# HGRN2 heads: decay factors built by in-place doubling with block products instead of log-sum matmuls and exponentials

A Trainium2 kernel in Tile, reviewed for correctness before it was run.

## The reference

~~~python
import jax, jax.numpy as jnp
from jax import lax
import numpy as np
D_MODEL = 1024
BATCH = 1
SEQ = 256
DEPTH = 2
N_MIXERS = 2
N_FOX = (DEPTH + 1) // 2
N_HGRN = DEPTH // 2
FOX_HEADS = 16
FOX_HEAD_DIM = D_MODEL // FOX_HEADS
FOX_BLOCK_Q = 128
HGRN_EXPAND = 128
HGRN_HEADS = D_MODEL // HGRN_EXPAND
HGRN_CHUNK = 64
D_FF = ((8 * D_MODEL // 3 + 127) // 128) * 128
N_SUB = 3
EPS = 1e-6
kernel_name = "fox_hgrn2_macaron_adaln_hybrid"
def _normal(k, shape, scale):
    return jax.random.normal(k, shape, jnp.float32) * scale
def setup_inputs(seed: int = 0) -> dict:
    key = jax.random.key(seed)
    ks = jax.random.split(key, 16)
    D, F = D_MODEL, D_FF
    return {
        "x": _normal(ks[0], (BATCH, SEQ, D), 1.0),
        "c": _normal(ks[1], (BATCH, D), 1.0),
        "ada_w": _normal(ks[2], (DEPTH, D, N_SUB * 3 * D), D ** -0.5),
        "ada_b": _normal(ks[3], (DEPTH, N_SUB * 3 * D), 0.02),
        "norm_g": 1.0 + _normal(ks[4], (DEPTH, N_SUB, D), 0.02),
        "ffn_w_up": _normal(ks[5], (DEPTH, 2, D, 2 * F), D ** -0.5),
        "ffn_w_down": _normal(ks[6], (DEPTH, 2, F, D), F ** -0.5),
        "fox_w_in": _normal(ks[7], (N_FOX, D, 4 * D + FOX_HEADS), D ** -0.5),
        "fox_b_f": 2.0 + _normal(ks[8], (N_FOX, FOX_HEADS), 0.5),
        "fox_w_out": _normal(ks[9], (N_FOX, D, D), D ** -0.5),
        "hgrn_w_in": _normal(ks[10], (N_HGRN, D, 4 * D), D ** -0.5),
        "hgrn_norm_g": 1.0 + _normal(ks[11], (N_HGRN, D), 0.02),
        "hgrn_w_out": _normal(ks[12], (N_HGRN, D, D), D ** -0.5),
        "hgrn_lb_logits": _normal(ks[13], (DEPTH, D), 0.5),
        "final_norm_g": 1.0 + _normal(ks[14], (D,), 0.02),
    }
def rms_norm(x, g):
    xf = x.astype(jnp.float32)
    y = xf * lax.rsqrt(jnp.mean(xf * xf, axis=-1, keepdims=True) + EPS)
    return (y * g.astype(jnp.float32)).astype(x.dtype)
def swiglu(h, w_up, w_down):
    a, b = jnp.split(h @ w_up, 2, axis=-1)
    return (jax.nn.silu(a) * b) @ w_down
def fox_attention(h, w_in, b_f, w_out):
    B, S, D = h.shape
    H, Dh, BQ = FOX_HEADS, FOX_HEAD_DIM, FOX_BLOCK_Q
    proj = h @ w_in
    heads = lambda t: t.reshape(B, S, H, Dh).transpose(0, 2, 1, 3)
    q = heads(proj[..., 0:D])
    k = heads(proj[..., D:2 * D])
    v = heads(proj[..., 2 * D:3 * D])
    g = proj[..., 3 * D:4 * D]
    logf = jax.nn.log_sigmoid((proj[..., 4 * D:] + b_f).astype(jnp.float32))
    cum = jnp.cumsum(logf, axis=1).transpose(0, 2, 1)
    nb = S // BQ
    q_blocks = q.reshape(B, H, nb, BQ, Dh).transpose(2, 0, 1, 3, 4)
    c_blocks = cum.reshape(B, H, nb, BQ).transpose(2, 0, 1, 3)
    k_pos = jnp.arange(S)
    scale = Dh ** -0.5
    def block(args):
        qb, cb, start = args
        s = (jnp.einsum('bhqd,bhkd->bhqk', qb, k).astype(jnp.float32) * scale
             + cb[..., None] - cum[:, :, None, :])
        q_pos = start + jnp.arange(BQ)
        s = jnp.where(k_pos[None, :] <= q_pos[:, None], s, -jnp.inf)
        p = jax.nn.softmax(s, axis=-1)
        return jnp.einsum('bhqk,bhkd->bhqd', p.astype(v.dtype), v)
    o = lax.map(block, (q_blocks, c_blocks, jnp.arange(nb) * BQ))
    o = o.transpose(1, 0, 3, 2, 4).reshape(B, S, D)
    o = o * jax.nn.sigmoid(g)
    return o @ w_out
def hgrn2(h, w_in, lb, g_norm, w_out):
    B, S, D = h.shape
    H, K, C = HGRN_HEADS, HGRN_EXPAND, HGRN_CHUNK
    nc = S // C
    proj = (h @ w_in).astype(jnp.float32)
    q = proj[..., 0:D]
    f = lb + (1.0 - lb) * jax.nn.sigmoid(proj[..., D:2 * D])
    v = jax.nn.silu(proj[..., 2 * D:3 * D])
    g = proj[..., 3 * D:4 * D]
    logf = jnp.log(f)
    k = 1.0 - f
    to_chunks = lambda t: t.reshape(B, nc, C, H, K).transpose(1, 0, 3, 2, 4)
    tri = jnp.tril(jnp.ones((C, C), dtype=bool))
    def step(state, inp):
        qc, kc, vc, gc = inp
        G = jnp.cumsum(gc, axis=2)
        o_inter = jnp.einsum('bhtk,bhkv->bhtv', qc * jnp.exp(G), state)
        diff = G[:, :, :, None, :] - G[:, :, None, :, :]
        decay = jnp.exp(jnp.where(tri[:, :, None], diff, -jnp.inf))
        A = jnp.einsum('bhtk,bhsk,bhtsk->bhts', qc, kc, decay)
        o_intra = jnp.einsum('bhts,bhsv->bhtv', A, vc)
        G_last = G[:, :, -1, :]
        state = (jnp.exp(G_last)[..., None] * state
                 + jnp.einsum('bhsk,bhsv->bhkv', kc * jnp.exp(G_last[:, :, None, :] - G), vc))
        return state, o_inter + o_intra
    state0 = jnp.zeros((B, H, K, K), jnp.float32)
    _, o = lax.scan(step, state0, (to_chunks(q), to_chunks(k), to_chunks(v), to_chunks(logf)))
    o = o.transpose(1, 0, 3, 2, 4)
    o = o * lax.rsqrt(jnp.mean(o * o, axis=-1, keepdims=True) + EPS)
    o = o * g_norm.astype(jnp.float32).reshape(H, K)
    o = o.reshape(B, S, D) * jax.nn.silu(g)
    return o.astype(h.dtype) @ w_out
def reference(x, c, ada_w, ada_b, norm_g, ffn_w_up, ffn_w_down, fox_w_in, fox_b_f,
              fox_w_out, hgrn_w_in, hgrn_norm_g, hgrn_w_out, hgrn_lb_logits, final_norm_g):
    B, S, D = x.shape
    cond = jax.nn.silu(c)
    sm = jax.nn.softmax(hgrn_lb_logits.astype(jnp.float32), axis=0)
    lower_bounds = jnp.cumsum(sm, axis=0) - sm[0]
    for i in range(DEPTH):
        mod = (cond @ ada_w[i] + ada_b[i]).reshape(B, N_SUB, 3, 1, D)
        h = rms_norm(x, norm_g[i, 0]) * (1.0 + mod[:, 0, 1]) + mod[:, 0, 0]
        x = x + 0.5 * mod[:, 0, 2] * swiglu(h, ffn_w_up[i, 0], ffn_w_down[i, 0])
        h = rms_norm(x, norm_g[i, 1]) * (1.0 + mod[:, 1, 1]) + mod[:, 1, 0]
        j = i // N_MIXERS
        if i % N_MIXERS == 0:
            y = fox_attention(h, fox_w_in[j], fox_b_f[j], fox_w_out[j])
        else:
            y = hgrn2(h, hgrn_w_in[j], lower_bounds[i], hgrn_norm_g[j], hgrn_w_out[j])
        x = x + mod[:, 1, 2] * y
        h = rms_norm(x, norm_g[i, 2]) * (1.0 + mod[:, 2, 1]) + mod[:, 2, 0]
        x = x + 0.5 * mod[:, 2, 2] * swiglu(h, ffn_w_up[i, 1], ffn_w_down[i, 1])
    return rms_norm(x, final_norm_g)
_drawn_inputs = setup_inputs
def setup_inputs(seed=0):
    import zlib
    import numpy as np
    out = dict(_drawn_inputs(seed))
    spreads = {}
    factors = {}
    for name, (base, spread) in spreads.items():
        noise = np.random.default_rng([zlib.crc32(name.encode()), seed]).standard_normal(out[name].shape)
        drawn = base * np.exp(spread * noise) if base else spread * noise
        out[name] = __import__('jax').numpy.asarray(drawn.astype(out[name].dtype))
    for name, factor in factors.items():
        out[name] = (out[name] * factor).astype(out[name].dtype)
    return out
~~~

## The kernel before

This version passed the check below.

Parts that the change does not touch are left out, as marked.

~~~python
import math
from contextlib import ExitStack
import numpy as np
import concourse.bacc as bacc
import concourse.bass as bass
import concourse.tile as tile
from concourse import mybir
from concourse.bass_utils import run_bass_kernel_spmd
F32 = mybir.dt.float32
F32R = mybir.dt.float32r
BF16 = mybir.dt.bfloat16
I32 = mybir.dt.int32
AF = mybir.ActivationFunctionType
ALU = mybir.AluOpType
AX = mybir.AxisListType
P = 128
S = 256
D = 1024
KC = D // P
FF = 2816
NF = FF // P
NSUB = 3
EPS = 1e-6
FH, FD = 16, 64
HH = 8
LEV = [64, 32, 16, 8, 4, 2, 1]
NEG = -1e30
TM = (len(LEV) - 1) * P
RAW_BUFS = 8
SPLIT_AHEAD = 2
SUM_LAG = 30
FOLD = (5, 4)
H_LAG = 0
HEAD = 7
QW = 128
NPE = 0
DEEP = 3
HG_LAG = (4, 7, 14, 12, 12)
FOX_LAG = (24, 6)
HG_ORDER = [("hgq", 0), ("hgv", 0), ("hgq", 1), ("hgv", 1), ("hgq", 2), ("hgq", 3),
            ("hgg", 0), ("hgg", 1), ("hgg", 2), ("hgg", 3)]
FOX_ORDER = [("foxv", 0), ("foxv", 1), ("foxqk", 0), ("foxqk", 1), ("foxqk", 2), ("foxqk", 3),
             ("foxg", 2), ("foxg", 3)]
SIDE = (3, 3)
E_POLL = 1
CUM_LAG = (20, 8)
NORM_LAG = (4, 5)
Y_LAG = 9
QUOTA = (24, 24, 34, 38)
ADA_HEAD = 5
ADA_TAIL = 6
HS = S + 2
def shape_constants():
    i = np.arange(P)
    ident = np.eye(P, dtype=np.float32)
    causal = np.where(i[None, :] > i[:, None], np.float32(NEG), np.float32(0)).astype(np.float32)
    lcross = (i[:, None] > i[None, :]).astype(np.float32)
    rcross = (i[:, None] >= i[None, :]).astype(np.float32)
    tl, tr = [], []
    masks = np.zeros((P, len(LEV), P), np.int32)
    for li, b in enumerate(LEV):
        T = np.zeros((P, P), np.float32)
        for t in range(P):
            g0 = t // (2 * b) * (2 * b)
            mid = g0 + b
            if t >= mid:
                T[mid:t + 1, t] = 1
            else:
                T[t + 1:mid, t] = 1
        tl.append(T)
        tr.append(T[::-1, ::-1][:, i ^ b])
        masks[:, li] = i[:, None] // b == i[None, :] // b
    sel4 = np.zeros((P, 4), np.float32)
    sel1 = np.zeros((P, 1), np.float32)
    for j in range(4):
        sel4[32 * j, j] = 1
        sel1[32 * j, 0] = 1
    selq = np.zeros((P, 16), np.float32)
    for h in range(16):
        selq[h, h] = -1
        selq[64 + h, h] = -1
    consts = np.concatenate([ident, causal, sel4, selq, sel1], axis=1)
    tmat = np.concatenate([lcross] + tl[:-2] + [rcross] + tr[:-2], axis=1)
    return (np.ascontiguousarray(consts), np.ascontiguousarray(tmat),
            np.ascontiguousarray(masks.reshape(P, -1)))
def flip(x):
    return np.ascontiguousarray(np.concatenate([x[:, :P], x[:, :P - 1:-1]], axis=1))
def pair(b, stride):
    return [[stride, 2], [2 * b, P // (2 * b)], [1, b]]
def pick(x, *dims):
    return bass.AP(x.tensor, x.offset, [list(x.ap[0])] + list(dims))
class Trunk:
    def __init__(self, ctx, tc, a, out, subs, final):
# ... lines 94 to 99 left out
        pool = lambda n, b, **k: ctx.enter_context(tc.tile_pool(name=n, bufs=b, **k))
        self.cp = pool("const", 1)
        self.rawp = pool("raw", RAW_BUFS)
        self.wp = pool("wh", SPLIT_AHEAD + 1)
        self.wk = pool("work", 2)
        self.mm = pool("mm", 3, space=bass.MemoryType.PSUM)
        self.aux = pool("aux", 5, space=bass.MemoryType.PSUM)
# ... lines 107 to 111 left out
    def bank(self, name):
        return self.aux.tile([P, 512], F32, tag="aux", name=name)
    def acc(self, name):
        return self.mm.tile([P, 512], F32, tag="mm", name=name)
    def w(self, name):
        return self.wk.tile([P, S], F32, tag="w", name=name, bufs=8)
    def side(self, key, gen, urgent=False):
        self.done.discard(key)
        if urgent:
            self.active.append([self.now, key, gen, True])
        else:
            self.waiting.append((key, gen))
    def advance(self, task):
        try:
# ... lines 126 to 130 left out
    def refill(self):
        while self.waiting and sum(not t[3] for t in self.active) < self.max_active:
            key, gen = self.waiting.pop(0)
            self.active.append([self.now, key, gen, False])
    def tick(self, n=1):
        for _ in range(n):
# ... lines 137 to 156 left out
    def plan(self):
        items = []
        subs = self.subs
        def ada(n, parts):
            l, s = divmod(n, NSUB)
            return [("ada", (l, s, part, k)) for part in parts for k in range(KC)]
# ... lines 163 to 267 left out
    def emit_raw(self):
# ... lines 269 to 271 left out
        t = self.rawp.tile([P, 1024], F32, tag="raw", name=f"raw{i}_{half}")
# ... lines 273 to 305 left out
    def split_gen(self, i):
# ... lines 307 to 316 left out
        if kind == "foxf":
            raw = self.take_raw()
            wf = []
            for tag in ("wh", "wl"):
                t = self.wp.tile([P, 2048], F32R, tag=tag, name=f"{tag}{i}")
# ... lines 322 to 329 left out
        if kind == "upk":
            wh, wl = [self.wp.tile([P, 2048], F32R, tag=t, name=f"{t}{i}")[:, :2 * HEAD * QW]
# ... lines 332 to 345 left out
        t = self.wp.tile([P, 2048], F32R, tag="wh", name=f"wh{i}")
        wh = t[:, :k * c].rearrange("p (k c) -> p k c", c=c)
        tl = self.wp.tile([P, 2048], F32R, tag="wl", name=f"wl{i}")
# ... lines 349 to 379 left out
    def ada_step(self, p, raw):
        nc = self.nc
        l, s, part, k = p
        if k == 0:
            self.ada_acc = self.wk.tile([P, D], F32, tag="adaacc", name=f"adaacc{l}{s}{part}", bufs=1)
# ... lines 385 to 389 left out
    def ada_chunk(self, p):
# ... lines 391 to 393 left out
        ac = self.wk.tile([P, 512], F32, tag="mx", name=f"adc{q}", bufs=6).rearrange("p (j c) -> p j c", j=2)
# ... lines 395 to 430 left out
    def ada_finish(self, l, s, part, total):
# ... lines 432 to 439 left out
        tr = self.wk.tile([P, S], F32, tag="adatr", name="adatr", bufs=1)
        nc.vector.transpose(tr, ps[:, :S])
        mod = self.wk.tile([P, 8], F32, tag=f"mod{part}", name=f"mod{l}{s}{part}", bufs=3)
# ... lines 443 to 445 left out
    def mod(self, l, s, what):
        if (l, s, what) not in self.mods:
            self.drain({("ada", l, s, ("shift", "gs", "gate").index(what))})
        return self.mods[(l, s, what)]
    def set_mods(self, l, s, part, mod):
# ... lines 451 to 453 left out
        elif part == 1:
            gs = self.wk.tile([P, 8], F32, tag="gs", name=f"gs{l}{s}", bufs=3)
# ... lines 456 to 462 left out
    def setup(self):
        nc, cp, a = self.nc, self.cp, self.a
        big = cp.tile([P, 11264], F32, tag="big", name="startbig")
        xt = [big[:, t * D:(t + 1) * D] for t in range(2)]
        xs = [big[:, (2 + t) * D:(3 + t) * D] for t in range(2)]
        xn = big[:, 4 * D:6 * D].rearrange("p (k c) -> p k c", c=S)
        abr = big[:72, 7296:7552].rearrange("p (l c) -> p l c", l=2)
        rows = big[:80, 7552:7680]
        crow = big[:8, 7680:7808]
        self.ident = cp.tile([P, P], F32, name="ident")
        cst = cp.tile([P, 149], F32, name="cst")
        warm = self.w("warm")
        nc.gpsimd.memset(warm[:, 0:1], 0.0)
        nc.scalar.activation(warm[:, 1:2], warm[:, 0:1], AF.Silu)
        nc.sync.dma_start(crow, a["c"].rearrange("b (r p) -> (b r) p", p=P))
        nc.sync.dma_start(self.ident, a["consts"][:, 0:P])
        self.mods = {}
        self.plan()
        r = lambda t: t.rearrange("(r p) -> r p", p=P)
        small = [(xt[0], a["x"][0, 0:P, :]),
                 (xt[1], a["x"][0, P:2 * P, :]),
# ... lines 484 to 487 left out
                 (rows[72:80, :], r(a["final_norm_g"])),
                 (cst, a["consts"][:, P:])]
        for dst, src in small[:2]:
            nc.sync.dma_start(dst, src)
        small = small[2:]
        while len(self.raw_queue) < RAW_BUFS:
            self.emit_raw()
            for dst, src in small[:2]:
                nc.sync.dma_start(dst, src)
            small = small[2:]
        self.ones = cp.tile([P, P], F32, name="ones")
        nc.vector.memset(self.ones, 1.0)
        self.sel4 = cst[:, 128:132]
        self.selq = cst[:, 132:148]
        self.sel1 = cst[:, 148:149]
        self.mhalf = cp.tile([P, 2], F32, name="mhalf")
        nc.gpsimd.memset(self.mhalf, -0.5)
        self.tm = cp.tile([P, TM], F32R, name="tm")
        self.identb = cp.tile([P, P], BF16, name="identb")
        self.maskb = cp.tile([P, P], BF16, name="maskb")
        self.hbuf = [cp.tile([P, KC, 2 * HS], F32R, name=f"hbuf{i}") for i in range(2)]
        self.bf = cp.tile([P, 1], F32, name="bf")
        self.lmask = cp.tile([P, len(LEV), P], I32, name="lmask")
        pv = self.bank("pv")
        nc.tensor.transpose(pv[:, :8], crow, self.ident[:8, :8])
        self.cond = cp.tile([P, 8], F32, name="cond")
        nc.scalar.activation(self.cond, pv[:, :8], AF.Silu)
        self.x = cp.tile([P, KC, S], F32, name="x")
        self.sq = None
        self.fold = None
        self.closing = False
        self.head_acc = {}
        ms = self.wk.tile([P, 2], F32, tag="rstd", name="rstd")
        for t in range(2):
            nc.scalar.activation(xs[t], xt[t], AF.Square, accum_out=ms[:, t:t + 1])
        nc.vector.tensor_scalar(ms, ms, 1.0 / D, EPS, ALU.mult, ALU.add)
        self.last_pow = nc.gpsimd.tensor_tensor(ms, ms, self.mhalf, ALU.pow).ins
        self.load_x(xt, self.x)
        for t in range(2):
            nc.vector.tensor_scalar(xs[t], xt[t], ms[:, t:t + 1], None, ALU.mult)
        pr = self.bank("pr")
        nc.tensor.transpose(pr[:, :80], rows, self.ident[:80, :80])
        self.vec = cp.tile([P, 80], F32, name="vec")
        nc.vector.tensor_copy(self.vec, pr[:, :80])
        pa = self.bank("pa")
        for l in range(2):
            nc.tensor.transpose(pa[:, l * 72:(l + 1) * 72], abr[:, l, :], self.ident[:72, :72])
        self.adab = cp.tile([P, 144], F32, name="adab")
        nc.vector.tensor_copy(self.adab, pa[:, :144])
        self.head_mod = cp.tile([P, 2, KC], F32, name="headmod")
        self.load_x(xs, xn)
        self.pf = [self.acc("pf") for _ in range(3)] + [self.bank("pf") for _ in range(HEAD - 3)]
        self.pf = [self.halves(p) for p in self.pf]
        l, s = divmod(self.subs[0], NSUB)
        n = QW // P
        cur = []
        for q in range(D // QW):
# ... lines 545 to 547 left out
            for k in range(q * n, (q + 1) * n):
                u = self.w("u")
                nc.scalar.activation(u, xn[:, k, :], AF.Identity, scale=self.head_mod[:, 1, k:k + 1],
                                     bias=self.head_mod[:, 0, k:k + 1])
                h = self.hbuf[0][:, k, :]
                v0 = nc.scalar.copy(h[:, :S], u)
                v1 = nc.vector.tensor_tensor(h[:, HS:HS + S], u, h[:, :S].bitcast(F32), ALU.subtract)
                self.last_shift = (v0.ins, v1.ins)
            for t in cur:
                self.head_products(*t)
            wh, wl = self.weights("upk")
            cur = [(q * n + i, wh[:, i], wl[:, i]) for i in range(n)]
        for t in cur:
            self.head_products(*t)
        with self.tc.issue_after(self.last_pow):
            for o in (0, 64):
                nc.gpsimd.memset(self.bf[o:o + 64, :], 0.0)
                nc.gpsimd.dma_start(self.bf[o:o + FH, :], a["fox_b_f"].rearrange("l h -> h l"))
        nc.vector.tensor_copy(self.tm[:, 0:1], self.hbuf[0][:, KC - 1, 0:1])
        nc.vector.tensor_copy(self.lmask[:, 0, 0:1], self.hbuf[0][:, KC - 1, 0:1].bitcast(I32))
        nc.gpsimd.dma_start(self.tm, a["tmat"][:, :TM])
        tm1 = self.wk.tile([P, D], F32R, tag="wide", name="tm1", bufs=1)
        nc.vector.tensor_copy(tm1[:, 0:1], self.hbuf[0][:, KC - 1, 0:1])
        nc.gpsimd.dma_start(tm1[:, :TM], a["tmat"][:, TM:])
        self.hg_tm = [self.tm, tm1]
        nc.gpsimd.dma_start(self.lmask, a["lmask"].rearrange("p (l c) -> p l c", c=P))
        with self.tc.issue_after(self.last_shift[1]):
            nc.vector.tensor_copy(self.identb, self.ident)
            nc.vector.tensor_copy(self.maskb, cst[:, 0:P])
    def load_x(self, src, dst):
        nc = self.nc
        for k in range(0, KC, 2):
            px = self.bank("px")
            for i in range(4):
                nc.tensor.transpose(px[:, i * P:(i + 1) * P], src[i % 2][:, (k + i // 2) * P:(k + i // 2 + 1) * P],
                                    self.ident)
            nc.scalar.copy(dst[:, k:k + 2, :].rearrange("p k c -> p (k c)"), px)
    def head_products(self, k, wh, wl):
        for b in range(HEAD):
            for c in range(2):
                o = (c * HEAD + b) * P
                self.mm3(self.pf[b][c], wh[:, o:o + P], wl[:, o:o + P], self.hbuf[0][:, k, :],
                         k == 0 and c == 0, k == KC - 1)
    def lb_setup(self):
        nc, cp = self.nc, self.cp
        lg = self.vec[:, 56:72].rearrange("p (l k) -> p l k", k=8)
        mx = cp.tile([P, 8], F32, name="lbmx")
        with self.tc.issue_after(self.last_shift[1]):
            nc.vector.tensor_tensor(mx, lg[:, 0], lg[:, 1], ALU.max)
        e = cp.tile([P, 2, 8], F32, name="lbe")
        for l in range(2):
            nc.vector.tensor_tensor(e[:, l], lg[:, l], mx, ALU.subtract)
        nc.scalar.activation(e, e, AF.Exp)
        sm = cp.tile([P, 8], F32, name="lbsm")
        nc.vector.tensor_tensor(sm, e[:, 0], e[:, 1], ALU.add)
        nc.vector.reciprocal(sm, sm)
        self.lb = cp.tile([P, 8], F32, name="lb")
        for l in range(2):
            nc.vector.tensor_tensor(e[:, l], e[:, l], sm, ALU.mult)
        nc.vector.tensor_tensor(self.lb, e[:, 0], e[:, 1], ALU.add)
        nc.vector.tensor_tensor(self.lb, self.lb, e[:, 0], ALU.subtract)
        self.oml = cp.tile([P, 8], F32, name="oml")
        nc.vector.tensor_scalar(self.oml, self.lb, -1.0, 1.0, ALU.mult, ALU.add)
        self.ghalf = cp.tile([P, 8], F32, name="ghalf")
        nc.vector.tensor_scalar(self.ghalf, self.vec[:, 48:56], 0.5, None, ALU.mult)
    def x_ready(self, k):
        nc = self.nc
        if self.fold:
# ... lines 616 to 618 left out
            nc.vector.scalar_tensor_tensor(u[:, HS:HS + S], self.x[:, k, :], gs, u[:, :S].bitcast(F32),
                                           ALU.mult, ALU.subtract)
        if self.closing:
            self.side(("y", k), self.y_task(k), True)
        if k == 0:
            self.sq = self.wk.tile([P, S], F32, tag="sqacc", name="sqacc", bufs=1)
# ... lines 625 to 632 left out
    def rstd(self):
# ... lines 634 to 639 left out
        r = self.wk.tile([P, 2], F32, tag="rstd", name="rstd")
# ... lines 641 to 643 left out
    def spread(self, r):
        nc = self.nc
        rp = self.bank("rb")
        for t in range(2):
            dg = self.wk.tile([P, P], F32, tag="diag", name="diag")
            nc.vector.tensor_scalar(dg, self.ident, r[:, t:t + 1], None, ALU.mult)
            nc.tensor.matmul(rp[:, t * P:(t + 1) * P], self.ones, dg, start=(t == 0), stop=True, skip_group_check=True)
        rb = self.wk.tile([P, S], F32, tag="rbs", name="rbs", bufs=1)
# ... lines 652 to 714 left out
    def unfold(self, ps):
        nc = self.nc
        t = [self.w("fold") for _ in range(2)]
        sw = self.wk.tile([P, 2], F32, tag="sw", name="sw", bufs=4)
# ... lines 719 to 768 left out
    def ffn(self, n):
        nc = self.nc
        l, s = divmod(n, NSUB)
        gx = self.cp.tile([P, NF, 512], F32R, tag="big", name=f"gx{l}{s}")
        def use(j, ps, sw=None):
            sa = self.w("sa")
            g = self.w("g")
# ... lines 776 to 829 left out
    def fox(self, n):
        nc, wk = self.nc, self.wk
        big = self.cp.tile([P, 11264], F32, tag="big", name="foxbig")
        self.max_active = SIDE[0]
        v = big[:, 0:2048].rearrange("p (t c) -> p t c", t=2)
        sg = big[:, 2048:4096].rearrange("p (k c) -> p k c", c=S)
        qk = [[big[:, 4096 + (2 * i + j) * 1024:][:, :1024].rearrange("p (h c) -> p h c", c=S) for j in range(2)]
              for i in range(2)]
        so = big[:, 8192:10240].rearrange("p (k c) -> p k c", c=S)
        have_g, have_o = set(), set()
        ox = self.ubuf
        def apply(j, o):
            og = self.w("og")
            nc.vector.scalar_tensor_tensor(og, sg[:, j, :], 1.0, o, ALU.add, ALU.mult)
            self.split_act(ox[:, j, :], og)
        def use_g(b, ps, sw=None):
            for c in range(2):
                j = 2 * b + c
                if sw is None:
                    nc.scalar.activation(sg[:, j, :], ps[c], AF.Tanh, scale=0.5)
                else:
                    hb = wk.tile([P, 1], F32, tag="hb", name="hb", bufs=4)
                    nc.vector.tensor_scalar(hb, sw[:, c:c + 1], 0.5, None, ALU.mult)
                    nc.scalar.activation(sg[:, j, :], ps[c], AF.Tanh, scale=0.5, bias=hb)
                have_g.add(j)
                if j in have_o:
# ... lines 856 to 858 left out
        wfh, wfl = self.weights("foxf")
        ps = self.acc("pz")
        M = 80
        for k in range(KC):
# ... lines 863 to 866 left out
        nc.vector.scalar_tensor_tensor(na[:M], z[:M], -1.0, z[:M], ALU.mult, ALU.min)
        nc.scalar.activation(na[:M], na[:M], AF.Exp)
        nc.scalar.activation(na[:M], na[:M], AF.Ln, bias=self.ones[:M, 0:1])
        nc.vector.scalar_tensor_tensor(z[:M], z[:M], 0.0, na[:M], ALU.min, ALU.subtract)
        cum = big[:, 10240:10496]
        zero = big[:, 10496:10752]
        nc.gpsimd.memset(zero, 0.0)
        nc.vector.tensor_tensor_scan(cum[:M, :P], z[:M, :P], zero[:M, :P], 0.0, ALU.add, ALU.add)
        for i in range(2):
            for t in qk[i]:
                for h in range(4):
                    lo = 64 if h % 2 == 0 else 0
                    nc.gpsimd.memset(t[lo:lo + 64, h, :], 0.0)
        def cum_tail():
            yield CUM_LAG[0]
            pz = self.bank("zt")
            nc.tensor.transpose(pz[:, :M], z[:M, P:], self.ident[:M, :M])
            zt = self.w("zt")
            nc.scalar.copy(zt[:, :M], pz[:, :M])
            yield CUM_LAG[1]
            pz = self.bank("cum")
            nc.tensor.matmul(pz[:M, :P], zt[:, :M], self.tm[:, :P].bitcast(F32), start=True, stop=True)
            nc.vector.scalar_tensor_tensor(cum[:M, P:], pz[:M, :P], cum[:M, P - 1:P], z[:M, P:], ALU.add, ALU.add)
        self.side("cum", cum_tail(), True)
        def use_qk(j):
            q, k = qk[j % 2]
            if j >= 2:
                self.drain({2 * (j - 2), 2 * (j - 2) + 1})
            else:
                for h in range(4):
                    lo = 64 if h % 2 == 0 else 0
                    nc.scalar.copy(k[lo:lo + FH, h, :], cum[lo:lo + FH, :])
            for which, dst in (("foxq", q), ("foxk", k)):
                ps = self.block(which, self.h)
                for c in range(2):
                    pc = ps[c]
                    sc = 0.125 if dst is q else 1.0
                    nc.scalar.activation(dst[0:64, 2 * c, :], pc[0:64, :], AF.Copy, scale=sc)
                    nc.scalar.activation(dst[64:128, 2 * c + 1, :], pc[64:128, :], AF.Copy, scale=sc)
            for h in range(4):
                lo = 64 if h % 2 == 0 else 0
                sel = self.selq[lo:lo + FH, 4 * j + h:4 * j + h + 1]
                nc.scalar.activation(q[lo:lo + FH, h, :], zero[lo:lo + FH, :], AF.Identity, bias=sel)
            for c in range(2):
                self.side(2 * j + c, self.fox_pair(2 * j + c, q[:, 2 * c:2 * c + 2, :], k[:, 2 * c:2 * c + 2, :],
# ... lines 912 to 920 left out
        self.open_next(n)
        self.out_proj("foxo", n, lambda k: self.drain({k}))
    def fox_pair(self, j, q, k, v, so, apply, have_g, have_o):
        nc, wk = self.nc, self.wk
        sm = wk.tile([P, 2, 2], F32, tag="sm", name="sm", bufs=3)
        nm = wk.tile([P, 2, 2], F32, tag="nm", name="nm", bufs=3)
        pp = []
        for e in range(2):
            ps = self.bank("sc")
            nc.tensor.matmul(ps[:, P:384], q[:, e, P:], k[:, e, :], start=True, stop=False, skip_group_check=True)
            nc.tensor.matmul(ps[:, 0:P], q[:, e, :P], k[:, e, :P], start=False, stop=False, skip_group_check=True)
            nc.tensor.matmul(ps[:, 256:384], self.maskb, self.identb, start=False, stop=False,
                             skip_group_check=True)
            nc.tensor.matmul(ps[:, 0:P], self.identb, self.maskb, start=False, stop=True, skip_group_check=True)
            nc.vector.tensor_reduce(nm[:, 0, e:e + 1], ps[:, 0:P], AX.X, ALU.max, negate=True)
            nc.vector.tensor_reduce(nm[:, 1, e:e + 1], ps[:, P:384], AX.X, ALU.max, negate=True)
            p = wk.tile([P, 512], F32, tag="mx", name="p", bufs=6)[:, :384]
            nc.scalar.activation(p[:, 0:P], ps[:, 0:P], AF.Exp, bias=nm[:, 0, e:e + 1],
                                 accum_out=sm[:, 0, e:e + 1])
            nc.scalar.activation(p[:, P:], ps[:, P:384], AF.Exp, bias=nm[:, 1, e:e + 1],
                                 accum_out=sm[:, 1, e:e + 1])
            pp.append(p)
        yield FOX_LAG[0]
        nc.vector.reciprocal(sm, sm)
        for e in range(2):
# ... lines 946 to 948 left out
        for e in range(2):
            pt = self.bank("pt")
            for i in range(3):
                nc.tensor.transpose(pt[:, i * P:(i + 1) * P], pp[e][:, i * P:(i + 1) * P], self.ident)
            t = wk.tile([P, 512], F32, tag="mx", name="pts", bufs=6)[:, :384]
            if e == 0:
                nc.vector.tensor_copy(t, pt[:, :384])
            else:
                nc.scalar.copy(t, pt[:, :384])
            pts.append(t)
        yield FOX_LAG[1]
        pr = self.bank("po")
        for e in range(2):
            o = pr[e * FD:(e + 1) * FD]
            hc = slice((2 * j + e) * FD, (2 * j + e + 1) * FD)
            nc.tensor.matmul(o[:, :S], v[:, 0, hc], pts[e][:, :S], start=True, stop=False, skip_group_check=True)
            nc.tensor.matmul(o[:, P:S], v[:, 1, hc], pts[e][:, S:], start=False, stop=True, skip_group_check=True)
        if j in have_g:
            apply(j, pr[:, :S])
        else:
            nc.scalar.copy(so[:, j, :], pr[:, :S])
        have_o.add(j)
    def hgrn(self, n):
        nc, wk = self.nc, self.wk
        if not hasattr(self, "lb"):
            self.lb_setup()
        big = self.cp.tile([P, 11264], F32, tag="big", name="hgbig")
        self.max_active = SIDE[1]
        reg = lambda i: big[:, 2048 * i:2048 * (i + 1)]
        v = reg(0).rearrange("p (t c) -> p t c", t=2)
        f = reg(1).rearrange("p (k c) -> p k c", c=S)
        kk = reg(2).rearrange("p (k c) -> p k c", c=S)
        q = reg(3).rearrange("p (k c) -> p k c", c=S)
        parts = [reg(4)[:, :D], reg(4)[:, D:]]
        parts += [big[:, 10240:], wk.tile([P, D], F32, tag="adaacc", name="E_adaacc", bufs=1)]
        parts = [t.rearrange("p (l c) -> p l c", c=P) for t in parts]
        self.hE = [parts[:2], parts[2:]]
        ox = self.ubuf
        self.hspare = wk.tile([P, S], F32, tag="adatr", name="hspare", bufs=1).rearrange("p (i c) -> p i c", i=2)
        def use_f(b, ps, sw=None):
            for c in range(2):
                h = 2 * b + c
                pc = ps[c]
                if sw is None:
                    sg = nc.scalar.activation(f[:, h, :], pc, AF.Sigmoid)
                else:
                    sg = nc.scalar.activation(f[:, h, :], pc, AF.Sigmoid, bias=sw[:, c:c + 1])
                self.last_sig = sg.ins
                nc.vector.tensor_scalar(f[:, h, :], f[:, h, :], self.oml[:, h:h + 1], self.lb[:, h:h + 1],
                                        ALU.mult, ALU.add)
                nc.vector.tensor_scalar(kk[:, h, :], f[:, h, :], -1.0, 1.0, ALU.mult, ALU.add)
        self.first_group(["hgf"] * FOLD[1], use_f)
        for b in range(FOLD[1], 4):
            use_f(b, self.block("hgf", self.h))
        with self.tc.issue_after(self.last_sig):
            for b in range(2):
                nc.scalar.activation(f[:, 4 * b:4 * b + 4, :], f[:, 4 * b:4 * b + 4, :], AF.Ln)
        def use_q(b, ps):
            for c in range(2):
                h = 2 * b + c
                nc.scalar.copy(q[:, h, :], ps[c])
                self.side(h, self.hgrn_head(h, q, kk, f, v))
        def use_g(b, ps):
            for c in range(2):
                h = 2 * b + c
                self.drain({h})
                pc = ps[c]
                t = self.w("gt")
                nc.scalar.activation(t, pc, AF.Tanh, scale=0.5)
                nc.vector.scalar_tensor_tensor(t, t, 1.0, pc, ALU.add, ALU.mult)
                o = self.w("ho")
                nc.vector.scalar_tensor_tensor(o, t, self.ghalf[:, h:h + 1], q[:, h, :], ALU.mult, ALU.mult)
# ... lines 1021 to 1025 left out
                self.v_token(kind, j, v, AF.Silu)
                self.v_ready.add(j)
            else:
                (use_q if kind == "hgq" else use_g)(j, self.block(kind, self.h))
        self.open_next(n)
        self.out_proj("hgo", n, lambda k: None)
    def hgrn_head(self, h, qs, kk, lf, v):
        nc, wk = self.nc, self.wk
        q, k = qs[:, h, :], kk[:, h, :]
        pt = self.bank("plf")
        for t in range(2):
            nc.tensor.transpose(pt[:, t * P:(t + 1) * P], lf[:, h, t * P:(t + 1) * P], self.ident)
        lt = wk.tile([P, 512], F32R, tag="mx", name="lt", bufs=6).rearrange("p (j s) -> p j s", j=2)
        nc.scalar.copy(lt[:, 0], pt[:, :S])
        nc.vector.tensor_tensor(lt[:, 1], pt[:, :S], lt[:, 0].bitcast(F32), ALU.subtract)
        yield HG_LAG[0]
        while h >= 2 and h - 2 not in self.e_done:
            yield E_POLL
        E = self.hE[h % 2]
        E0, E1 = E
        for t in range(2):
            pd = self.bank("pd")
            for j in range(2):
                nc.tensor.matmul(pd, lt[:, j, t * P:(t + 1) * P], self.hg_tm[t][:, :512], start=(j == 0), stop=(j == 1))
            nc.scalar.activation(E0[:, t::2], pd.rearrange("p (l c) -> p l c", c=P), AF.Exp)
            yield HG_LAG[1]
        pd = self.bank("pd")
        for t in range(2):
            for j in range(2):
                nc.tensor.matmul(pd[:, t * S:(t + 1) * S], lt[:, j, t * P:(t + 1) * P], self.hg_tm[t][:, 512:TM],
                                 start=(t == 0 and j == 0), stop=(j == 1), skip_group_check=True)
        nc.scalar.activation(E1[:, :4].rearrange("p (l t) c -> p t l c", t=2),
                             pd.rearrange("p (t l c) -> p t l c", t=2, c=P), AF.Exp)
        nc.scalar.activation(E1[:, 4:8:2], lf[:, h, :].rearrange("p (t c) -> p t c", t=2), AF.Exp)
        yield HG_LAG[1]
        lev = [E0[:, 2 * li:2 * li + 2] for li in range(1, 4)] + [E1[:, 2 * li:2 * li + 2] for li in range(4)]
        lev = [x.rearrange("p t c -> p (t c)") for x in lev]
        nc.vector.tensor_tensor(E0[:, 0, :], E0[:, 0, :], k[:, :P], ALU.mult)
        nc.vector.tensor_tensor(E0[:, 1, :], E0[:, 1, :], q[:, P:], ALU.mult)
        free = self.hspare[:, h % 2, :]
        ab = []
        for x, b in zip(lev[:-2], LEV):
            nc.vector.tensor_tensor(pick(free, *pair(b, b)), pick(x, *pair(b, P)), pick(k, *pair(b, P + b)), ALU.mult)
            nc.vector.tensor_tensor(pick(x[:, P:], *pair(b, b)), pick(x[:, b:], *pair(b, P)),
                                    pick(q[:, b:], *pair(b, P - b)), ALU.mult)
            ab.append((free, x[:, P:]))
            free = x[:, :P]
        f = E1[:, 4:].rearrange("p l c -> p (l c)")
        x5, x6 = lev[-2][:, P:], lev[-1][:, P:]
        at = lambda x, o, stride: pick(x[:, o:], [stride, 2], [4, P // 4])
        nc.vector.tensor_tensor(pick(x6, *pair(1, 1)), pick(f[:, 1:], *pair(1, S - 1)), pick(q[:, 1:], *pair(1, P - 1)),
                                ALU.mult)
        nc.vector.tensor_tensor(at(free, 0, 3), at(k, 0, P + 3), at(f, 1, S + 1), ALU.mult)
        nc.vector.tensor_copy(at(free, 1, 1), at(k, 1, P + 1))
        nc.vector.tensor_tensor(at(x5, 0, 3), at(q, 2, P - 1), at(f, 2, S - 1), ALU.mult)
        nc.vector.tensor_tensor(x5[:, 1::4], x6[:, 2::4], f[:, 2:P:4], ALU.mult)
        nc.vector.tensor_tensor(x5[:, 2::4], x6[:, 1::4], f[:, S + 1:S + P:4], ALU.mult)
        ab.append((free, x5))
        free = f[:, :P]
        nc.vector.tensor_copy(pick(free, *pair(1, 1)), pick(k, *pair(1, P + 1)))
        ab.append((free, x6))
        yield HG_LAG[2]
        at = wk.tile([P, 512], F32, tag="mx", name="at", bufs=6)
        pc = self.bank("pc")
        for t in range(2):
            nc.tensor.matmul(pc[:, t * P:(t + 1) * P], k[:, t * P:(t + 1) * P], q[:, t * P:(t + 1) * P],
                             start=(t == 0), stop=True, skip_group_check=True)
        nc.tensor.matmul(pc[:, S:S + P], E0[:, 0, :], E0[:, 1, :], start=False, stop=True, skip_group_check=True)
        for t in range(2):
            nc.vector.tensor_tensor(at[:, t * P:(t + 1) * P], self.ident, pc[:, t * P:(t + 1) * P], ALU.mult)
        nc.scalar.copy(at[:, S:S + P], pc[:, S:S + P])
        for l0, l1 in ((0, 4), (4, len(LEV))):
            pa = self.bank("pA")
            for li in range(l0, l1):
                o = (li - l0) * P
                nc.tensor.matmul(pa[:, o:o + P], *ab[li], start=(o == 0), stop=True, skip_group_check=True)
            for li in range(l0, l1):
                b = LEV[li]
                nc.vector.copy_predicated(pick(at[:, b:], *pair(b, P - b)), pick(self.lmask[:, li, :], *pair(b, b)),
                                          pick(pa[:, (li - l0) * P:], *pair(b, b)))
        self.e_done.add(h)
        yield HG_LAG[3]
        while h // 4 not in self.v_ready:
            yield 4
        po = self.bank("pho")
        hc = slice(h * P, (h + 1) * P)
        nc.tensor.matmul(po[:, :P], at[:, :P], v[:, 0, hc], start=True, stop=True, skip_group_check=True)
        nc.tensor.matmul(po[:, P:S], at[:, S:S + P], v[:, 0, hc], start=False, stop=False, skip_group_check=True)
        nc.tensor.matmul(po[:, P:S], at[:, P:S], v[:, 1, hc], start=False, stop=True, skip_group_check=True)
        on = self.w("hon")
        ms = wk.tile([P, 2], F32, tag="hms", name="hms")
# ... lines 1117 to 1119 left out
        nc.vector.tensor_scalar(ms, ms, 1.0 / P, EPS, ALU.mult, ALU.add)
        nc.gpsimd.tensor_tensor(ms, ms, self.mhalf, ALU.pow)
        for t in range(2):
            nc.scalar.activation(on[:, t * P:(t + 1) * P], po[:, t * P:(t + 1) * P], AF.Copy, scale=ms[:, t:t + 1])
        yield HG_LAG[4]
        pr = self.bank("hpr")
        for t in range(2):
            nc.tensor.transpose(pr[:, t * P:(t + 1) * P], on[:, t * P:(t + 1) * P], self.ident)
        nc.scalar.copy(q, pr[:, :S])
    def open_close(self):
        self.closing = True
        self.y = [self.wk.tile([P, D], F32, tag=t, name=f"y_{t}", bufs=1) for t in ("adaacc", "wide")]
    def y_task(self, k):
        nc = self.nc
        u = self.x[:, k, :]
        if self.final:
            u = self.w("uf")
            nc.scalar.activation(u, self.x[:, k, :], AF.Copy, scale=self.vec[:, 72 + k:73 + k])
        yield Y_LAG
        ps = self.bank("fin")
        for t in range(2):
            nc.tensor.transpose(ps[:, t * P:(t + 1) * P], u[:, t * P:(t + 1) * P], self.ident)
        for t in range(2):
            nc.scalar.copy(self.y[t][:, k * P:(k + 1) * P], ps[:, t * P:(t + 1) * P])
    def finish(self):
        nc = self.nc
        with self.tc.high_priority():
            r = self.rstd()
        self.drain({("y", k) for k in range(KC)})
# ... lines 1149 to 1156 left out
    def run(self):
        self.setup()
        self.h, self.ubuf = self.hbuf
        for n in self.subs:
            l, s = divmod(n, NSUB)
# ... lines 1162 to 1168 left out
_INS = ["x", "c", "ada_w", "ada_b", "norm_g", "ffn_w_up", "ffn_w_down", "fox_w_in", "fox_b_f", "fox_w_out",
        "hgrn_w_in", "hgrn_norm_g", "hgrn_w_out", "hgrn_lb_logits", "final_norm_g"]
def build(inputs, subs=(0, 1, 2, 3, 4, 5), final=True):
# ... lines 1172 to 1177 left out
    for name, arr in every.items():
        arrays[f"in_{name}_dram"] = arr
        args[name] = nc.dram_tensor(f"in_{name}_dram", arr.shape, mybir.dt.from_np(arr.dtype),
                                    kind="ExternalInput").ap()
    out = nc.dram_tensor("out_0_dram", (1, S, D), F32, kind="ExternalOutput").ap()
# ... lines 1183 to 1191 left out
~~~

## The change

The change removes the Ln, transpose, split, triangular-matrix matmul and Exp path that produced per-level decay factors in the HGRN2 layer. Products of the forget gates over aligned blocks of 2, 4, …, 64 columns are computed once for all heads. Each head then multiplies those block products into `q` and `k` in place, doubling the block length level by level and copying a packed snapshot for each level's matmul. This saves PSUM banks, tensor work and activation-table switches, and it shrinks the `tmat` constant to one 128×128 triangle.

~~~diff
--- before.py
+++ after.py
@@ -24,9 +24,8 @@
 FH, FD = 16, 64
 HH = 8
 LEV = [64, 32, 16, 8, 4, 2, 1]
 NEG = -1e30
-TM = (len(LEV) - 1) * P
 RAW_BUFS = 8
 SPLIT_AHEAD = 2
 SUM_LAG = 30
 FOLD = (5, 4)
@@ -34,9 +33,9 @@
 HEAD = 7
 QW = 128
 NPE = 0
 DEEP = 3
-HG_LAG = (4, 7, 14, 12, 12)
+HG_LAG = (4, 4, 5, 12, 12)
 FOX_LAG = (24, 6)
 HG_ORDER = [("hgq", 0), ("hgv", 0), ("hgq", 1), ("hgv", 1), ("hgq", 2), ("hgq", 3),
             ("hgg", 0), ("hgg", 1), ("hgg", 2), ("hgg", 3)]
 FOX_ORDER = [("foxv", 0), ("foxv", 1), ("foxqk", 0), ("foxqk", 1), ("foxqk", 2), ("foxqk", 3),
@@ -54,22 +53,10 @@
     i = np.arange(P)
     ident = np.eye(P, dtype=np.float32)
     causal = np.where(i[None, :] > i[:, None], np.float32(NEG), np.float32(0)).astype(np.float32)
     lcross = (i[:, None] > i[None, :]).astype(np.float32)
-    rcross = (i[:, None] >= i[None, :]).astype(np.float32)
-    tl, tr = [], []
     masks = np.zeros((P, len(LEV), P), np.int32)
     for li, b in enumerate(LEV):
-        T = np.zeros((P, P), np.float32)
-        for t in range(P):
-            g0 = t // (2 * b) * (2 * b)
-            mid = g0 + b
-            if t >= mid:
-                T[mid:t + 1, t] = 1
-            else:
-                T[t + 1:mid, t] = 1
-        tl.append(T)
-        tr.append(T[::-1, ::-1][:, i ^ b])
         masks[:, li] = i[:, None] // b == i[None, :] // b
     sel4 = np.zeros((P, 4), np.float32)
     sel1 = np.zeros((P, 1), np.float32)
     for j in range(4):
@@ -79,10 +66,9 @@
     for h in range(16):
         selq[h, h] = -1
         selq[64 + h, h] = -1
     consts = np.concatenate([ident, causal, sel4, selq, sel1], axis=1)
-    tmat = np.concatenate([lcross] + tl[:-2] + [rcross] + tr[:-2], axis=1)
-    return (np.ascontiguousarray(consts), np.ascontiguousarray(tmat),
+    return (np.ascontiguousarray(consts), np.ascontiguousarray(lcross),
             np.ascontiguousarray(masks.reshape(P, -1)))
 def flip(x):
     return np.ascontiguousarray(np.concatenate([x[:, :P], x[:, :P - 1:-1]], axis=1))
 def pair(b, stride):
@@ -501,9 +487,10 @@
         self.selq = cst[:, 132:148]
         self.sel1 = cst[:, 148:149]
         self.mhalf = cp.tile([P, 2], F32, name="mhalf")
         nc.gpsimd.memset(self.mhalf, -0.5)
-        self.tm = cp.tile([P, TM], F32R, name="tm")
+        self.tm = cp.tile([P, P], F32R, name="tm")
+        self.tots = cp.tile([P, 480], F32, name="tots")
         self.identb = cp.tile([P, P], BF16, name="identb")
         self.maskb = cp.tile([P, P], BF16, name="maskb")
         self.hbuf = [cp.tile([P, KC, 2 * HS], F32R, name=f"hbuf{i}") for i in range(2)]
         self.bf = cp.tile([P, 1], F32, name="bf")
@@ -564,13 +551,9 @@
                 nc.gpsimd.memset(self.bf[o:o + 64, :], 0.0)
                 nc.gpsimd.dma_start(self.bf[o:o + FH, :], a["fox_b_f"].rearrange("l h -> h l"))
         nc.vector.tensor_copy(self.tm[:, 0:1], self.hbuf[0][:, KC - 1, 0:1])
         nc.vector.tensor_copy(self.lmask[:, 0, 0:1], self.hbuf[0][:, KC - 1, 0:1].bitcast(I32))
-        nc.gpsimd.dma_start(self.tm, a["tmat"][:, :TM])
-        tm1 = self.wk.tile([P, D], F32R, tag="wide", name="tm1", bufs=1)
-        nc.vector.tensor_copy(tm1[:, 0:1], self.hbuf[0][:, KC - 1, 0:1])
-        nc.gpsimd.dma_start(tm1[:, :TM], a["tmat"][:, TM:])
-        self.hg_tm = [self.tm, tm1]
+        nc.gpsimd.dma_start(self.tm, a["tmat"])
         nc.gpsimd.dma_start(self.lmask, a["lmask"].rearrange("p (l c) -> p l c", c=P))
         with self.tc.issue_after(self.last_shift[1]):
             nc.vector.tensor_copy(self.identb, self.ident)
             nc.vector.tensor_copy(self.maskb, cst[:, 0:P])
@@ -884,9 +867,9 @@
             zt = self.w("zt")
             nc.scalar.copy(zt[:, :M], pz[:, :M])
             yield CUM_LAG[1]
             pz = self.bank("cum")
-            nc.tensor.matmul(pz[:M, :P], zt[:, :M], self.tm[:, :P].bitcast(F32), start=True, stop=True)
+            nc.tensor.matmul(pz[:M, :P], zt[:, :M], self.tm.bitcast(F32), start=True, stop=True)
             nc.vector.scalar_tensor_tensor(cum[:M, P:], pz[:M, :P], cum[:M, P - 1:P], z[:M, P:], ALU.add, ALU.add)
         self.side("cum", cum_tail(), True)
         def use_qk(j):
             q, k = qk[j % 2]
@@ -978,32 +961,30 @@
         v = reg(0).rearrange("p (t c) -> p t c", t=2)
         f = reg(1).rearrange("p (k c) -> p k c", c=S)
         kk = reg(2).rearrange("p (k c) -> p k c", c=S)
         q = reg(3).rearrange("p (k c) -> p k c", c=S)
-        parts = [reg(4)[:, :D], reg(4)[:, D:]]
-        parts += [big[:, 10240:], wk.tile([P, D], F32, tag="adaacc", name="E_adaacc", bufs=1)]
-        parts = [t.rearrange("p (l c) -> p l c", c=P) for t in parts]
-        self.hE = [parts[:2], parts[2:]]
+        tail = wk.tile([P, D], F32, tag="adaacc", name="E_adaacc", bufs=1)
+        slots = [reg(4)[:, i * P:(i + 1) * P] for i in range(16)]
+        slots += [t[:, i * P:(i + 1) * P] for t in (big[:, 10240:], tail) for i in range(8)]
+        self.snaps = [slots[:14], slots[16:30]]
+        self.tot2 = wk.tile([P, D], F32, tag="wide", name="tot2", bufs=1)
+        self.tot4 = [reg(4)[:, 14 * P:], tail[:, 6 * P:]]
         ox = self.ubuf
-        self.hspare = wk.tile([P, S], F32, tag="adatr", name="hspare", bufs=1).rearrange("p (i c) -> p i c", i=2)
         def use_f(b, ps, sw=None):
             for c in range(2):
                 h = 2 * b + c
                 pc = ps[c]
                 if sw is None:
-                    sg = nc.scalar.activation(f[:, h, :], pc, AF.Sigmoid)
+                    nc.scalar.activation(f[:, h, :], pc, AF.Sigmoid)
                 else:
-                    sg = nc.scalar.activation(f[:, h, :], pc, AF.Sigmoid, bias=sw[:, c:c + 1])
-                self.last_sig = sg.ins
+                    nc.scalar.activation(f[:, h, :], pc, AF.Sigmoid, bias=sw[:, c:c + 1])
                 nc.vector.tensor_scalar(f[:, h, :], f[:, h, :], self.oml[:, h:h + 1], self.lb[:, h:h + 1],
                                         ALU.mult, ALU.add)
                 nc.vector.tensor_scalar(kk[:, h, :], f[:, h, :], -1.0, 1.0, ALU.mult, ALU.add)
         self.first_group(["hgf"] * FOLD[1], use_f)
         for b in range(FOLD[1], 4):
             use_f(b, self.block("hgf", self.h))
-        with self.tc.issue_after(self.last_sig):
-            for b in range(2):
-                nc.scalar.activation(f[:, 4 * b:4 * b + 4, :], f[:, 4 * b:4 * b + 4, :], AF.Ln)
+        self.totals(f)
         def use_q(b, ps):
             for c in range(2):
                 h = 2 * b + c
                 nc.scalar.copy(q[:, h, :], ps[c])
@@ -1028,82 +1009,86 @@
             else:
                 (use_q if kind == "hgq" else use_g)(j, self.block(kind, self.h))
         self.open_next(n)
         self.out_proj("hgo", n, lambda k: None)
-    def hgrn_head(self, h, qs, kk, lf, v):
+    def totals(self, f):
+        nc = self.nc
+        halve = lambda o, x: nc.vector.tensor_tensor(o, x[:, 0::2], x[:, 1::2], ALU.mult)
+        flat = f.rearrange("p h c -> p (h c)")
+        halve(self.tot2, flat)
+        for i in range(2):
+            halve(self.tot4[i], self.tot2[:, i * 512:(i + 1) * 512])
+            halve(self.tots[:, i * P:(i + 1) * P], self.tot4[i])
+        o = 0
+        for n in (256, 128, 64):
+            halve(self.tots[:, o + n:o + n + n // 2], self.tots[:, o:o + n])
+            o += n
+    def total(self, h, f, b):
+        if b == 1:
+            return f[:, h, :]
+        n = S // b
+        if b == 2:
+            return self.tot2[:, h * n:(h + 1) * n]
+        if b == 4:
+            return self.tot4[h // 4][:, h % 4 * n:(h % 4 + 1) * n]
+        o = {8: 0, 16: 256, 32: 384, 64: 448}[b] + h * n
+        return self.tots[:, o:o + n]
+    def grow(self, x, t, b, left):
+        m = P // b
+        if left:
+            v, w = pick(x, *pair(b, P + b)), pick(t[:, 1:], [m - 1, 2], [2, m // 2], [0, b])
+        else:
+            v, w = pick(x[:, b:], *pair(b, P - b)), pick(t, [m + 1, 2], [2, m // 2], [0, b])
+        self.nc.vector.tensor_tensor(v, v, w, ALU.mult)
+    def hgrn_head(self, h, qs, kk, f, v):
         nc, wk = self.nc, self.wk
         q, k = qs[:, h, :], kk[:, h, :]
-        pt = self.bank("plf")
-        for t in range(2):
-            nc.tensor.transpose(pt[:, t * P:(t + 1) * P], lf[:, h, t * P:(t + 1) * P], self.ident)
-        lt = wk.tile([P, 512], F32R, tag="mx", name="lt", bufs=6).rearrange("p (j s) -> p j s", j=2)
-        nc.scalar.copy(lt[:, 0], pt[:, :S])
-        nc.vector.tensor_tensor(lt[:, 1], pt[:, :S], lt[:, 0].bitcast(F32), ALU.subtract)
-        yield HG_LAG[0]
         while h >= 2 and h - 2 not in self.e_done:
             yield E_POLL
-        E = self.hE[h % 2]
-        E0, E1 = E
-        for t in range(2):
-            pd = self.bank("pd")
-            for j in range(2):
-                nc.tensor.matmul(pd, lt[:, j, t * P:(t + 1) * P], self.hg_tm[t][:, :512], start=(j == 0), stop=(j == 1))
-            nc.scalar.activation(E0[:, t::2], pd.rearrange("p (l c) -> p l c", c=P), AF.Exp)
-            yield HG_LAG[1]
-        pd = self.bank("pd")
-        for t in range(2):
-            for j in range(2):
-                nc.tensor.matmul(pd[:, t * S:(t + 1) * S], lt[:, j, t * P:(t + 1) * P], self.hg_tm[t][:, 512:TM],
-                                 start=(t == 0 and j == 0), stop=(j == 1), skip_group_check=True)
-        nc.scalar.activation(E1[:, :4].rearrange("p (l t) c -> p t l c", t=2),
-                             pd.rearrange("p (t l c) -> p t l c", t=2, c=P), AF.Exp)
-        nc.scalar.activation(E1[:, 4:8:2], lf[:, h, :].rearrange("p (t c) -> p t c", t=2), AF.Exp)
-        yield HG_LAG[1]
-        lev = [E0[:, 2 * li:2 * li + 2] for li in range(1, 4)] + [E1[:, 2 * li:2 * li + 2] for li in range(4)]
-        lev = [x.rearrange("p t c -> p (t c)") for x in lev]
-        nc.vector.tensor_tensor(E0[:, 0, :], E0[:, 0, :], k[:, :P], ALU.mult)
-        nc.vector.tensor_tensor(E0[:, 1, :], E0[:, 1, :], q[:, P:], ALU.mult)
-        free = self.hspare[:, h % 2, :]
-        ab = []
-        for x, b in zip(lev[:-2], LEV):
-            nc.vector.tensor_tensor(pick(free, *pair(b, b)), pick(x, *pair(b, P)), pick(k, *pair(b, P + b)), ALU.mult)
-            nc.vector.tensor_tensor(pick(x[:, P:], *pair(b, b)), pick(x[:, b:], *pair(b, P)),
-                                    pick(q[:, b:], *pair(b, P - b)), ALU.mult)
-            ab.append((free, x[:, P:]))
-            free = x[:, :P]
-        f = E1[:, 4:].rearrange("p l c -> p (l c)")
-        x5, x6 = lev[-2][:, P:], lev[-1][:, P:]
-        at = lambda x, o, stride: pick(x[:, o:], [stride, 2], [4, P // 4])
-        nc.vector.tensor_tensor(pick(x6, *pair(1, 1)), pick(f[:, 1:], *pair(1, S - 1)), pick(q[:, 1:], *pair(1, P - 1)),
-                                ALU.mult)
-        nc.vector.tensor_tensor(at(free, 0, 3), at(k, 0, P + 3), at(f, 1, S + 1), ALU.mult)
-        nc.vector.tensor_copy(at(free, 1, 1), at(k, 1, P + 1))
-        nc.vector.tensor_tensor(at(x5, 0, 3), at(q, 2, P - 1), at(f, 2, S - 1), ALU.mult)
-        nc.vector.tensor_tensor(x5[:, 1::4], x6[:, 2::4], f[:, 2:P:4], ALU.mult)
-        nc.vector.tensor_tensor(x5[:, 2::4], x6[:, 1::4], f[:, S + 1:S + P:4], ALU.mult)
-        ab.append((free, x5))
-        free = f[:, :P]
-        nc.vector.tensor_copy(pick(free, *pair(1, 1)), pick(k, *pair(1, P + 1)))
-        ab.append((free, x6))
-        yield HG_LAG[2]
-        at = wk.tile([P, 512], F32, tag="mx", name="at", bufs=6)
+        slots = self.snaps[h % 2]
         pc = self.bank("pc")
         for t in range(2):
             nc.tensor.matmul(pc[:, t * P:(t + 1) * P], k[:, t * P:(t + 1) * P], q[:, t * P:(t + 1) * P],
                              start=(t == 0), stop=True, skip_group_check=True)
-        nc.tensor.matmul(pc[:, S:S + P], E0[:, 0, :], E0[:, 1, :], start=False, stop=True, skip_group_check=True)
+        yield HG_LAG[0]
+        at = wk.tile([P, 512], F32, tag="mx", name="at", bufs=6)
         for t in range(2):
             nc.vector.tensor_tensor(at[:, t * P:(t + 1) * P], self.ident, pc[:, t * P:(t + 1) * P], ALU.mult)
-        nc.scalar.copy(at[:, S:S + P], pc[:, S:S + P])
-        for l0, l1 in ((0, 4), (4, len(LEV))):
+        nc.vector.tensor_tensor(q, q, f[:, h, :], ALU.mult)
+        ups = LEV[::-1]
+        def snap(i):
+            b = ups[i]
+            nc.scalar.copy(pick(slots[2 * i], *pair(b, b)), pick(k, *pair(b, P + b)))
+            nc.scalar.copy(pick(slots[2 * i + 1], *pair(b, b)), pick(q[:, b:], *pair(b, P - b)))
+        def level(l0, l1, cross):
             pa = self.bank("pA")
-            for li in range(l0, l1):
-                o = (li - l0) * P
-                nc.tensor.matmul(pa[:, o:o + P], *ab[li], start=(o == 0), stop=True, skip_group_check=True)
-            for li in range(l0, l1):
-                b = LEV[li]
-                nc.vector.copy_predicated(pick(at[:, b:], *pair(b, P - b)), pick(self.lmask[:, li, :], *pair(b, b)),
-                                          pick(pa[:, (li - l0) * P:], *pair(b, b)))
+            for i in range(l0, l1):
+                o = (i - l0) * P
+                nc.tensor.matmul(pa[:, o:o + P], slots[2 * i], slots[2 * i + 1], start=(o == 0), stop=True,
+                                 skip_group_check=True)
+            if cross:
+                nc.tensor.matmul(pa[:, 3 * P:], k[:, :P], q[:, P:], start=False, stop=True, skip_group_check=True)
+                nc.scalar.copy(at[:, S:S + P], pa[:, 3 * P:])
+            for i in range(l0, l1):
+                b = ups[i]
+                nc.vector.copy_predicated(pick(at[:, b:], *pair(b, P - b)),
+                                          pick(self.lmask[:, LEV.index(b), :], *pair(b, b)),
+                                          pick(pa[:, (i - l0) * P:], *pair(b, b)))
+        snap(0)
+        for i, b in enumerate(ups):
+            yield HG_LAG[1]
+            t = self.total(h, f, b)
+            if i < len(ups) - 1:
+                self.grow(q, t, b, False)
+                self.grow(k, t, b, True)
+                snap(i + 1)
+            else:
+                nc.vector.tensor_scalar(q[:, P:P + b], q[:, P:P + b], t[:, 3:4], None, ALU.mult)
+                nc.vector.tensor_scalar(k[:, :b], k[:, :b], t[:, 1:2], None, ALU.mult)
+            if i == 4:
+                level(0, 4, False)
+        yield HG_LAG[2]
+        level(4, 7, True)
         self.e_done.add(h)
         yield HG_LAG[3]
         while h // 4 not in self.v_ready:
             yield 4
~~~

## The check

The check is the build for the chip, then a run in the instruction-level simulator with its race detector on. The run must end, and the outputs must be finite and agree with the reference within bounds. The ways it can end:

A. it passes
B. a data race: two accesses to the same memory (SBUF, PSUM or DRAM) that nothing orders, a PSUM bank conflict among them
C. a semaphore race: a wait that different increments can meet, or an increment or clear that is not ordered with a wait and can change what the wait sees
D. deadlock or hang: instructions wait on each other for ever, whether the build finds the cycle, the simulator stops, or the run times out
E. NaN or inf turns up in an output or on the way
F. wrong values: finite, but they differ from the reference by more than the check allows
G. a read of memory that was never written or still holds another tile's data, or an access out of bounds
H. the build refuses the kernel: no space, an operand or instruction that the hardware rules do not allow, or a check of the builder such as low-precision accumulation
I. the chip stops the program with an error

## The review, before the run

**Index algebra (highest risk).** Columns 128–255 hold time reversed, as `flip` shows. At block length b, `q` must hold the product from its b-block's start through t, and `k` the product from s+1 to its b-block's end.
- Start: `tensor_tensor(q, q, f[:, h, :])` gives f_t, and `k` needs factor 1. This is correct for b=1.
- `grow(q)`, half 0: blocks 2g+1 take `t[2g]`. Half 1: the left-hand columns, later in time, take `t[m+1+2g]`. Correct.
- `grow(k)`, half 0: blocks 2g take `t[1+2g]`. Half 1: the right-hand columns take `t[m+2g]`. Correct.
- The largest index at b=1 is 129+126=255 for `q` and 1+127+126=254 for `k`. Both are inside the 256 columns.
- Cross term: `k[:, :64]` takes block 1 and `q[:, 128:192]` takes block 3, the earlier-time block. This matches the old `lcross`/`rcross` products.

**Block totals.** `tot2` is 8×128=1024 columns. Each `tot4` is 4×64=256. `tots` holds 256+128+64+32=480, at offsets 0, 256, 384 and 448, as `total` expects. Every read column is written.

**Storage.** `reg(4)` supplies slots 0–13, and columns 14P–16P are `tot4[0]`. `big[:, 10240:]` supplies slots 16–23. `tail` supplies 24–29, and its columns from 6P on are `tot4[1]`. Nothing overlaps, and seven levels need 14 slots. `pair(b, b)` covers all 128 slot columns, so no matmul reads unwritten bytes.

**Order within a head.** The diagonal matmuls read the original `q` and `k`, and are coded before the in-place multiply. `level(0, 4)` runs at i=4, after snapshots 0–5. `level(4, 7, True)` follows snapshot 6 and both final scalings. Tile orders these accesses from the access patterns. Slot reuse is also gated by `while h >= 2 and h - 2 not in self.e_done`.

**PSUM.** The first matmul in each `pc` and `pa` has `start=True`, which clears the bank's written bits. Later matmuls with `start=False` hit disjoint columns and overwrite; the Trainium skill's PSUM page describes this. The cross product uses the free 3P–4P columns. The ScalarE and VectorE reads of `pa` share a bank, as those of `pc` did before, and Tile serialises them.

**Slots.**
- Three active heads hold at most three `at` tiles, against six `mx` buffers.
- `pc` is released by its diagonal multiplies, which do not depend on later banks.
- `wide` loses `tm1` and gains `tot2`; the visible later user is `y`, in the closing layer.

**Least trusted place.** `tail` shares the single `adaacc` buffer. Its first write moves from head 1 up to `totals`. If an adaLN accumulation or `ada_finish` were coded after head 0's banks, slots could wait in a circle. `QUOTA` sums to 120, which equals five sublayers times 24 items. Its four entries fit sublayers 0–3 (cumulative 24, 48, 82, 120, always at least what the next sublayer needs). The old `E_adaacc` and `hspare` also needed adaLN to be finished by then. This looks safe, though the planning code is not shown.

**Operands.** The zero-step reads `[0, b]` are inputs only. In-place outputs use the same pattern as their input. There are three free dims, as before. All SBUF operands start at partition 0. `self.tm.bitcast(F32)` is called on a whole tile where a slice was used before. `rearrange` is already called on whole tiles, so this should work. The DMA into the float32r tile stays on gpsimd, which may cast. `cum_tail` used only the first 128 columns of `tmat`, which are still `lcross`.

**Capacity.** `tm` falls from 3072 to 512 bytes per partition and `tots` adds 1920, so SBUF use drops.

**Numerics.** Gates lie in (0, 1], so products can only shrink. Underflow to zero matches the exponential in the reference. No division or logarithm remains on this path, and fp32 products are at least as accurate as the split log sums.

Chances: A 0.88, B 0.01, C 0.01, D 0.03, E 0.01, F 0.03, G 0.01, H 0.02, I 0.00.

Forecast: A

## The result

The version passed the check. It also gave the right result on a Trainium2 chip.

## Why

The version passed the check and also gave the right result on a Trainium2 chip. No run with a part left out is shown, so each slip named below is reasoning from the code and was not run.

**Snapshot against in-place growth.** Level b needs `k` and `q` scaled within b-blocks, before they grow to 2b. The loop calls `self.grow(q, t, b, False)` and `self.grow(k, t, b, True)`, then `snap(i + 1)`. `snap(0)` stands before the loop, so slot pair i always holds block length `ups[i]`. Snapping one growth later would give finite but wrong scores.

**The diagonal.** The decay at s = t is 1. The `pc` matmuls read `k` and `q` before `nc.vector.tensor_tensor(q, q, f[:, h, :], ALU.mult)` in code order, so Tile makes the multiply wait for those reads. With the two swapped, every diagonal entry would carry an extra f.

**Reversed second half.** Columns 128–255 run backwards in time. `grow` therefore steps from one half to the other by `P - b` for `q` and `P + b` for `k`, with total strides `m + 1` and `m - 1`, where m = P // b. At b = 1 the largest total index is 255 for `q` and 254 for `k`, both inside 256 columns. The last step scales `q[:, P:P + b]` by `t[:, 3:4]` and `k[:, :b]` by `t[:, 1:2]`. Block 3 is the earlier part of the second half, and block 1 the later part of the first. Exchanging a pair of strides would pair columns with the wrong totals or run past the end of an operand.

**Block totals.** `tot2` fills 8 × 128 columns, each `tot4` 4 × 64, and `tots` 256 + 128 + 64 + 32 = 480. The offsets in `total`, 0, 256, 384 and 448, match the order in which `totals` writes them. Every head starts at a multiple of 256 in `flat`, so no block crosses a head.

**Shared storage.** Slots 0–13 end where `reg(4)[:, 14 * P:]` begins. Slots 24–29 end where `tail[:, 6 * P:]` begins. Taking all 16 slots in either region would overwrite totals that later heads still read.

**Slots used again.** Heads h and h + 2 share `self.snaps[h % 2]`, and up to three heads are active. The wait `while h >= 2 and h - 2 not in self.e_done` puts the later head's copies after `level(4, 7, True)` in code order. Tile then orders the writes behind the matmul reads. Without the wait, the later head's copies could be coded between a snapshot and its matmul. That would be wrong values, not a race, because Tile would follow the wrong code order faithfully.

**PSUM.** In `pc` and each `pa`, the first matmul has start set. The later ones write disjoint columns on all 128 partitions without it, so they overwrite cleared positions. The cross product takes `pa[:, 3 * P:]`, which is free in the group of three levels.

**Single-buffer tags.** `tail` takes the `adaacc` slot, now first written in `totals`, and `tot2` takes `wide`, which `tm1` no longer holds. The build found no cycle over these slots. The planning code that finishes the modulation work is left out, so the exact order there is not settled.

**Numerics.** Gates lie between 0 and 1, up to rounding, so products do not grow, and no logarithm remains on this path. The size of the error, and how near it is to the bound, is not shown. Nor is any speed.

## On a chip

A simulator pass alone leaves open whether the PSUM written bits behave on silicon as simulated; the Trainium skill's page "PSUM — Partial Sum Buffer" describes them as kept per 32-partition quadrant and column on trn2. The outputs sharing a bank in `pc` and in each `pa` cover all 128 partitions and use disjoint columns, which the code shows, and the chip run reported above gave the right result. How many chip runs were made, and at what speed, is not shown.

## The review in hindsight

The forecast was right. The deciding step was the index algebra: "At block length b, `q` must hold the product from its b-block's start through t, and `k` the product from s+1 to its b-block's end." The review then tested both halves of `grow`, the largest indices and the final cross scaling against that invariant, which closed the main way to wrong values. The slot map of `reg(4)` and `tail` closed the main way to overwritten data.

It did not work through the destination of `copy_predicated`. There, slot columns map back through `pair(b, b)` to `at` columns through `pair(b, P - b)`, and the partition must equal the column of `k` within its half. It does: in half 1, slot column 2bg + b + c comes from `k` column P + b + 2bg + c.

The sentence "fp32 products are at least as accurate as the split log sums" was asserted, not derived. The pass shows only that the error stayed within bounds. The adaLN slot order was rightly marked as least trusted and left partly open.

## What to carry to other kernels

When a recurrence is rebuilt by in-place doubling, write down what each buffer must hold at every level, then check that each snapshot is taken before the next growth, in both the forward and the reversed half. When heads share scratch slots, check that the generator's waits put the reuse after the last read in code order, since Tile keeps conflicting accesses in the order in which the code is written and cannot tell that it is the wrong one. When totals and scratch share one region, count the columns of each to the end.
